# Issue order and pacing of the weight and activation loads, with one more staging buffer and adjusted SBUF padding

A Trainium2 kernel in Tile, reviewed for correctness before it was run.

## The reference

~~~python
import jax, jax.numpy as jnp
from jax import lax
import numpy as np
D_MODEL = 2048
BATCH = 1
SEQ = 256
DEPTH = 1
D_CONV = D_MODEL // 2
CONV_GROUPS = 16
CONV_WIDTH = 3
D_ATTN = D_MODEL - D_CONV
N_HEADS = 8
HEAD_DIM = D_ATTN // N_HEADS
D_MIX = D_CONV + D_ATTN
D_IN = 4 * D_CONV + 4 * D_ATTN
MOBA_BLOCK = 256
MOBA_TOPK = 3
Q_CHUNK = 64
EPS = 1e-6
kernel_name = "hymba_conv_moba_hybrid"
def rms_norm(x, gain):
    xf = x.astype(jnp.float32)
    y = xf * lax.rsqrt(jnp.mean(xf * xf, axis=-1, keepdims=True) + EPS)
    return (y * gain.astype(jnp.float32)).astype(x.dtype)
def short_gated_conv(h, b_gate, c_gate, conv_w):
    seq = h.shape[1]
    u = c_gate * h
    u_pad = jnp.pad(u, ((0, 0), (CONV_WIDTH - 1, 0), (0, 0)))
    conv = u_pad[:, 0:seq] * conv_w[0]
    for tap in range(1, CONV_WIDTH):
        conv = conv + u_pad[:, tap:tap + seq] * conv_w[tap]
    return b_gate * conv
def moba_attention(q, k, v):
    bsz, n_heads, seq, hd = q.shape
    n_blocks = -(-seq // MOBA_BLOCK)
    pad = n_blocks * MOBA_BLOCK - seq
    k_pad = jnp.pad(k, ((0, 0), (0, 0), (0, pad), (0, 0)))
    v_pad = jnp.pad(v, ((0, 0), (0, 0), (0, pad), (0, 0)))
    k_blocks = k_pad.reshape(bsz, n_heads, n_blocks, MOBA_BLOCK, hd)
    v_blocks = v_pad.reshape(bsz, n_heads, n_blocks, MOBA_BLOCK, hd)
    k_mean = jnp.mean(k_blocks.astype(jnp.float32), axis=3)
    k_sel = min(MOBA_TOPK, n_blocks)
    scale = hd ** -0.5
    n_chunks = seq // Q_CHUNK
    q_chunks = q.reshape(bsz, n_heads, n_chunks, Q_CHUNK, hd).transpose(2, 0, 1, 3, 4)
    b_idx = jnp.arange(bsz)[:, None, None]
    h_idx = jnp.arange(n_heads)[None, :, None]
    block_ids = jnp.arange(n_blocks)
    slot_ids = jnp.arange(k_sel)
    key_offsets = jnp.arange(MOBA_BLOCK)
    def chunk_fn(args):
        ci, q_blk = args
        start = ci * Q_CHUNK
        own = start // MOBA_BLOCK
        q_pos = start + jnp.arange(Q_CHUNK)
        gate = jnp.einsum('bhqd,bhnd->bhqn', q_blk.astype(jnp.float32), k_mean)
        gate = jnp.where(block_ids < own, gate, -jnp.inf)
        _, sel = lax.top_k(gate, k_sel)
        sel_valid = slot_ids < own
        k_own = lax.dynamic_index_in_dim(k_blocks, own, axis=2, keepdims=False)
        v_own = lax.dynamic_index_in_dim(v_blocks, own, axis=2, keepdims=False)
        s_own = jnp.einsum('bhqd,bhkd->bhqk', q_blk, k_own).astype(jnp.float32) * scale
        k_pos = own * MOBA_BLOCK + key_offsets
        s_own = jnp.where(k_pos[None, :] <= q_pos[:, None], s_own, -jnp.inf)
        scores = []
        for slot in range(k_sel):
            k_g = k_blocks[b_idx, h_idx, sel[..., slot]]
            s = jnp.einsum('bhqd,bhqkd->bhqk', q_blk, k_g).astype(jnp.float32) * scale
            scores.append(jnp.where(sel_valid[slot], s, -jnp.inf))
        scores.append(s_own)
        probs = jax.nn.softmax(jnp.concatenate(scores, axis=-1), axis=-1).astype(v.dtype)
        out = jnp.einsum('bhqk,bhkd->bhqd', probs[..., k_sel * MOBA_BLOCK:], v_own)
        for slot in range(k_sel):
            v_g = v_blocks[b_idx, h_idx, sel[..., slot]]
            p_slot = probs[..., slot * MOBA_BLOCK:(slot + 1) * MOBA_BLOCK]
            out = out + jnp.einsum('bhqk,bhqkd->bhqd', p_slot, v_g)
        return out.astype(q.dtype)
    outs = lax.map(chunk_fn, (jnp.arange(n_chunks), q_chunks))
    return outs.transpose(1, 2, 0, 3, 4).reshape(bsz, n_heads, seq, hd)
def setup_inputs(seed: int = 0) -> dict:
    key = jax.random.key(seed)
    ks = jax.random.split(key, 9)
    x = jax.random.normal(ks[0], (BATCH, SEQ, D_MODEL), jnp.float32)
    norm_gain = 1.0 + 0.1 * jax.random.normal(ks[1], (DEPTH, D_MODEL), jnp.float32)
    w_in = jax.random.normal(ks[2], (DEPTH, D_MODEL, D_IN), jnp.float32) * D_MODEL ** -0.5
    conv_w = jax.random.normal(ks[3], (DEPTH, CONV_WIDTH, D_CONV), jnp.float32) * CONV_WIDTH ** -0.5
    q_norm_gain = 1.0 + 0.1 * jax.random.normal(ks[4], (DEPTH, HEAD_DIM), jnp.float32)
    k_norm_gain = 1.0 + 0.1 * jax.random.normal(ks[5], (DEPTH, HEAD_DIM), jnp.float32)
    conv_out_gain = 1.0 + 0.1 * jax.random.normal(ks[6], (DEPTH, D_CONV), jnp.float32)
    attn_out_gain = 1.0 + 0.1 * jax.random.normal(ks[7], (DEPTH, D_ATTN), jnp.float32)
    w_out = jax.random.normal(ks[8], (DEPTH, D_MIX, D_MODEL), jnp.float32) * D_MIX ** -0.5
    return {"x": x, "norm_gain": norm_gain, "w_in": w_in, "conv_w": conv_w,
            "q_norm_gain": q_norm_gain, "k_norm_gain": k_norm_gain,
            "conv_out_gain": conv_out_gain, "attn_out_gain": attn_out_gain, "w_out": w_out}
def reference(x, norm_gain, w_in, conv_w, q_norm_gain, k_norm_gain, conv_out_gain, attn_out_gain, w_out):
    bsz, seq, _ = x.shape
    split_points = [D_CONV, 2 * D_CONV, 3 * D_CONV, 4 * D_CONV,
                    4 * D_CONV + D_ATTN, 4 * D_CONV + 2 * D_ATTN, 4 * D_CONV + 3 * D_ATTN]
    for layer in range(DEPTH):
        h = rms_norm(x, norm_gain[layer])
        proj = jnp.einsum('bsd,de->bse', h, w_in[layer])
        h_conv, b_gate, c_gate, z_conv, q, k, v, z_attn = jnp.split(proj, split_points, axis=-1)
        y_conv = short_gated_conv(h_conv, b_gate, c_gate, conv_w[layer])
        y_conv = rms_norm(y_conv, conv_out_gain[layer]) * jax.nn.silu(z_conv)
        q = rms_norm(q.reshape(bsz, seq, N_HEADS, HEAD_DIM), q_norm_gain[layer]).transpose(0, 2, 1, 3)
        k = rms_norm(k.reshape(bsz, seq, N_HEADS, HEAD_DIM), k_norm_gain[layer]).transpose(0, 2, 1, 3)
        v = v.reshape(bsz, seq, N_HEADS, HEAD_DIM).transpose(0, 2, 1, 3)
        y_attn = moba_attention(q, k, v).transpose(0, 2, 1, 3).reshape(bsz, seq, D_ATTN)
        y_attn = rms_norm(y_attn, attn_out_gain[layer]) * jax.nn.silu(z_attn)
        y = jnp.concatenate([y_conv, y_attn], axis=-1)
        x = x + jnp.einsum('bse,ed->bsd', y, w_out[layer])
    return x
_drawn_inputs = setup_inputs
def setup_inputs(seed=0):
    import zlib
    import numpy as np
    out = dict(_drawn_inputs(seed))
    spreads = {}
    factors = {}
    for name, (base, spread) in spreads.items():
        noise = np.random.default_rng([zlib.crc32(name.encode()), seed]).standard_normal(out[name].shape)
        drawn = base * np.exp(spread * noise) if base else spread * noise
        out[name] = __import__('jax').numpy.asarray(drawn.astype(out[name].dtype))
    for name, factor in factors.items():
        out[name] = (out[name] * factor).astype(out[name].dtype)
    return out
~~~

## The kernel before

This version passed the check below.

~~~python
from contextlib import ExitStack
import numpy as np
import concourse.bass as bass
import concourse.tile as tile
from concourse import mybir
from concourse._compat import with_exitstack
from concourse.masks import make_identity
F32 = mybir.dt.float32
FR = mybir.dt.float32r
BF16 = mybir.dt.bfloat16
AF = mybir.ActivationFunctionType
OP = mybir.AluOpType
AX = mybir.AxisListType
P = 128
SEQ = 256
NT = SEQ // P
DM = 2048
KT = DM // P
DG = 1024
CW = 512
HD = 128
NH = DG // HD
HPC = CW // HD
GW = 2 * P
NG = DG // GW
GPT = GW // P
EPS = 1e-6
MASKED = -3.0e38
A_ORDER = [(name, c) for c in range(DG // CW) for name in "qkv"]
B_ORDER = [("a", g) for g in range(NG)] + [(name, g) for g in range(NG) for name in "hcbz"]
FIRST = {name: n * DG for n, name in enumerate("hbczqkva")}
G_Q, G_K, G_C, G_A, C_W = 0, 1, 2, 10, 18
NPAR = C_W + 3 * DG // P
LEAD = 3
LOADS = LEAD + 3
SINGLE = 4
NWARM = 10
SHIFT, UNSHIFTED = 16, (3, KT // 2)
@with_exitstack
def hybrid_layer(ctx: ExitStack, tc: tile.TileContext, xT, x, w_a, w_b, w_out, par, out):
    nc = tc.nc
    cst = ctx.enter_context(tc.tile_pool(name="cst", bufs=1))
    wp = ctx.enter_context(tc.tile_pool(name="wp", bufs=LEAD + 2))
    tp = ctx.enter_context(tc.tile_pool(name="tp", bufs=1))
    ps = ctx.enter_context(tc.tile_pool(name="ps", bufs=1, space=bass.MemoryType.PSUM))
    ctx.enter_context(tc.manual_schedule())
    def t2k(shape=(CW,)):
        n = int(np.prod(shape))
        t = tp.tile([P, CW + 64], F32, name="t2k", bufs=12)[:, :n]
        return t.rearrange("p (a b) -> p a b", a=shape[0]) if len(shape) > 1 else t
    def aux():
        return ps.tile([P, CW], F32, name="aux", bufs=4)
    cst.tile([P, 224], F32, name="pad_front")
    xs = cst.tile([P, KT, 2, SEQ], FR, name="xs")
    yh = cst.tile([P, KT, SEQ], FR, name="yh")
    yl = cst.tile([P, KT, SEQ], FR, name="yl")
    prm = cst.tile([P, NPAR], F32, name="prm")
    warm = cst.tile([P, P], BF16, name="warm")
    nc.vector.memset(warm, 0.0)
    a = aux()
    for i in range(NWARM):
        nc.tensor.matmul(a.rearrange("p (a b) -> p a b", b=P), warm, warm[:, None, :].to_broadcast([P, CW // P, P]),
                         start=i == 0, stop=i == NWARM - 1)
    spark = cst.tile([P, 1], F32, name="spark")
    neg_half = cst.tile([P, NT * HPC], F32, name="neg_half")
    nc.gpsimd.memset(neg_half, -0.5)
    cst.tile([P, 16], F32, name="pad_ones")
    ones = cst.tile([P, P], FR, name="ones")
    nc.vector.tensor_scalar(ones, warm, 1.0, None, op0=OP.add)
    ident = cst.tile([P, P], F32, name="ident")
    make_identity(nc, ident)
    msk = cst.tile([P, 3, P], F32, name="msk")
    nc.gpsimd.memset(msk, 0.0)
    for b in (0, 2):
        nc.gpsimd.affine_select(out=msk[:, b], in_=msk[:, b], compare_op=OP.is_ge, fill=MASKED, base=0,
                                pattern=[[-1, P]], channel_multiplier=1)
    todo = {}
    def at(slot, f, *args):
        todo.setdefault(slot, []).append((f, args))
    def then(slot, f, g, *args):
        r = f(*args)
        at(slot, g, *args, r)
    def by_parts(acc, stationary, moving, first, last):
        (sh, sl), (mh, ml) = stationary, moving
        nc.tensor.matmul(acc, sh, mh, start=first, stop=False)
        nc.tensor.matmul(acc, sh, ml, start=False, stop=False)
        nc.tensor.matmul(acc, sl, mh, start=False, stop=last)
    def rsqrt(dst, ms):
        nc.gpsimd.tensor_tensor(dst, ms, neg_half[:, :ms.shape[-1]], op=OP.pow)
    sums = {}
    def add_squares(key, src):
        sq = tp.tile([P, CW], F32, name="sq", bufs=2)
        nc.scalar.activation(sq.rearrange("p (a t) -> p a t", a=2), src, AF.Square)
        if key not in sums:
            s = sums[key] = cst.tile([P, SEQ], F32, name="sums_" + key)
            nc.vector.tensor_add(s, sq[:, :SEQ], sq[:, SEQ:])
        else:
            for i in range(2):
                nc.vector.tensor_add(sums[key], sums[key], sq[:, i * SEQ:(i + 1) * SEQ])
    def split_rows(src):
        hi, lo = (tp.tile([P, SEQ], FR, name=n, bufs=1) for n in ("row_h", "row_l"))
        nc.scalar.activation(hi, src, AF.Copy)
        nc.vector.tensor_tensor(lo, src, hi.bitcast(F32), op=OP.subtract)
        return hi, lo
    def partition_sums(hi, lo):
        a = aux()
        nc.tensor.matmul(a[:, :SEQ], ones, hi, start=True, stop=False)
        nc.tensor.matmul(a[:, :SEQ], ones, lo, start=False, stop=True)
        return a
    def by_token(dst, a):
        for t in range(NT):
            d = tp.tile([P, P], F32, name="diag", bufs=2)
            nc.vector.tensor_tensor_reduce(out=d, in0=a[:, t * P:(t + 1) * P], in1=ident, scale=1.0, scalar=0.0,
                                           op0=OP.mult, op1=OP.add, accum_out=dst[:, t:t + 1])
    def token_sums(slot, key, f):
        def summed(a):
            ms = tp.tile([P, NT], F32, name="ms_t", bufs=2)
            by_token(ms, a)
            f(ms)
        at(slot, lambda: at(slot + 2, lambda hl=split_rows(sums[key]): at(slot + 3, summed, partition_sums(*hl))))
    x_raw = {}
    def load_xT(k, n):
        if k % 2 == 0:
            x_raw[k // 2] = t2k((2, SEQ + 1))
        (nc.sync if k else nc.scalar).dma_start(x_raw[k // 2][:, k % 2:k % 2 + n], xT[:, k:k + n])
        if k == 0:
            nc.scalar.activation(spark, warm[:, :1], AF.Copy)
    def split_x(k):
        src, g = x_raw[k // 2][:, k % 2, :SEQ], x_raw[k // 2][:, k % 2, SEQ:]
        nc.scalar.activation(xs[:, k, 0], src, AF.Copy, scale=g)
        nc.vector.scalar_tensor_tensor(xs[:, k, 1], src, g, xs[:, k, 0].bitcast(F32), op0=OP.mult, op1=OP.subtract)
    rx = cst.tile([P, NT], F32, name="rx")
    rxb = cst.tile([P, SEQ], F32, name="rxb")
    rx2b = cst.tile([P, SEQ], F32, name="rx2b")
    def x_rms(ms):
        nc.vector.tensor_scalar(ms, ms, 1.0 / DM, EPS, op0=OP.mult, op1=OP.add)
        rsqrt(rx, ms)
    def x_diagonal():
        d = t2k((SEQ,))
        for t in range(NT):
            nc.vector.tensor_scalar(d[:, t * P:(t + 1) * P], ident, rx[:, t:t + 1], None, op0=OP.mult)
        return d
    def x_rowed(a):
        nc.scalar.activation(rxb, a[:, :SEQ], AF.Copy)
        nc.scalar.activation(rx2b, a[:, :SEQ], AF.Square)
    qk_0, v_sb, sq, ssq_h, r_h, qn = {}, {}, {}, {}, {}, {}
    oT = cst.tile([P, NH, SEQ], F32, name="oT")
    scale = HD ** -0.5
    def head_squares(key, t, acc):
        sq[key, t] = tp.tile([P, HPC, HD], F32, name="sq", bufs=2)
        nc.scalar.activation(sq[key, t], acc, AF.Square)
    def head_sums(key):
        ssq_h[key] = tp.tile([P, NT, HPC], F32, name="ssq", bufs=2)
        for t in range(NT):
            nc.vector.tensor_reduce(ssq_h[key][:, t], sq.pop((key, t)), axis=AX.X, op=OP.add)
    def head_rms(key):
        ssq = ssq_h[key]
        for t in range(NT):
            nc.vector.tensor_scalar(ssq[:, t], ssq[:, t], rx[:, t:t + 1], rx[:, t:t + 1], op0=OP.mult, op1=OP.mult)
        r_h[key] = tp.tile([P, NT, HPC], F32, name="r", bufs=2)
        ms = tp.tile([P, NT * HPC], F32, name="ms", bufs=2)
        nc.vector.tensor_scalar(ms, ssq.rearrange("p t h -> p (t h)"), 1.0 / HD, EPS, op0=OP.mult, op1=OP.add)
        rsqrt(r_h[key].rearrange("p t h -> p (t h)"), ms)
    def head_norm(key, t, acc):
        f = tp.tile([P, HPC], F32, name="f", bufs=2)
        nc.vector.tensor_scalar(f, r_h[key][:, t], rx[:, t:t + 1], None, op0=OP.mult)
        qn[key, t] = t2k((HPC, HD))
        nc.vector.tensor_mul(qn[key, t], acc.rearrange("p (h d) -> p h d", h=HPC),
                             f[:, :, None].to_broadcast([P, HPC, HD]))
    def head_transposes(key, t, col):
        a = aux()
        for i in range(HPC):
            nc.tensor.transpose(a[:, i * P:(i + 1) * P], qn[key, t][:, i], ident)
        return a
    def k_parts(c):
        return (y[:, c * HPC:(c + 1) * HPC] for y in (yh, yl))
    def q1_parts(c):
        n = HPC * P // SEQ
        return (y[:, KT // 2 + c * n:KT // 2 + (c + 1) * n].rearrange("p a (b t) -> p (a b) t", t=P) for y in (yh, yl))
    def head_transposed(key, t, col, a):
        (name, c), src, g = key, a.rearrange("d (h t) -> d h t", h=HPC), prm[:, col:col + 1]
        if t == 0:
            qk_0[key] = tp.tile([P, HPC, P], F32, name="qk_0", bufs=4)
            nc.scalar.activation(qk_0[key], src, AF.Copy, scale=g)
        if name == "k":
            hi, lo = (y[:, :, t * P:(t + 1) * P] for y in k_parts(c))
        elif t == 1:
            hi, lo = q1_parts(c)
        else:
            return
        nc.scalar.activation(hi, src, AF.Copy, scale=g)
        nc.vector.scalar_tensor_tensor(lo, src, g, hi.bitcast(F32), op0=OP.mult, op1=OP.subtract)
    sc, mx, pr, pT, den = {}, {}, {}, {}, {}
    def scores(h):
        c, i = divmod(h, HPC)
        a = sc[h] = aux()
        nc.tensor.matmul(a[:, :P], qk_0["q", c][:, i], qk_0["k", c][:, i], start=True, stop=True)
        by_parts(a[:, P:3 * P], [q[:, i] for q in q1_parts(c)], [k[:, i] for k in k_parts(c)], True, True)
    parts = ((0, slice(0, P)), (1, slice(P, 3 * P)))
    def mask(h):
        s = pr[h] = tp.tile([P, 3 * P], F32, name="s", bufs=3)
        mx[h] = tp.tile([P, NT], F32, name="mx", bufs=2)
        m = msk.rearrange("p b k -> p (b k)")
        for t, sl in parts:
            nc.vector.tensor_tensor_reduce(out=s[:, sl], in0=sc[h][:, sl], in1=m[:, sl], scale=-scale, scalar=3.0e38,
                                           op0=OP.add, op1=OP.min, accum_out=mx[h][:, t:t + 1])
    def exponent(h):
        p = tp.tile([P, 3 * P], F32, name="p", bufs=3)
        den[h] = tp.tile([P, NT], F32, name="den", bufs=2)
        for t, sl in parts:
            nc.scalar.activation(p[:, sl], pr[h][:, sl], AF.Exp, scale=-1.0, bias=mx[h][:, t:t + 1],
                                 accum_out=den[h][:, t:t + 1])
        pr[h] = p
    def normalize(h):
        rden = tp.tile([P, NT], F32, name="rden", bufs=2)
        nc.vector.reciprocal(rden, den[h])
        for t, sl in parts:
            nc.vector.tensor_scalar(pr[h][:, sl], pr[h][:, sl], rden[:, t:t + 1], None, op0=OP.mult)
    def p_transposes(h):
        a = pT[h] = aux()
        for b in range(3):
            nc.tensor.transpose(a[:, b * P:(b + 1) * P], pr[h][:, b * P:(b + 1) * P], ident)
    def p_transposed(h):
        a, (hi, lo) = pT[h], (tp.tile([P, SEQ], FR, name=n, bufs=2) for n in ("pTh", "pTl"))
        p1 = tp.tile([P, P], F32, name="pT1", bufs=2)
        pT[h] = hi, lo, p1
        nc.scalar.activation(hi, a[:, :SEQ], AF.Copy)
        nc.vector.tensor_tensor(lo, a[:, :SEQ], hi.bitcast(F32), op=OP.subtract)
        nc.scalar.activation(p1, a[:, SEQ:3 * P], AF.Copy)
    def attend(h):
        c, i = divmod(h, HPC)
        a = sc[h] = aux()
        vh, vl, v1 = (v[:, i * HD:(i + 1) * HD] for v in v_sb[c])
        hi, lo, p1 = pT[h]
        by_parts(a[:, :SEQ], (vh, vl), (hi, lo), True, False)
        nc.tensor.matmul(a[:, P:SEQ], v1, p1, start=False, stop=True)
    def attended(h):
        nc.scalar.activation(oT[:, h], sc[h][:, :SEQ], AF.Copy)
    def split_y(y, kt, col):
        for i in range(GPT):
            src, g = y[:, i], prm[:, col + i:col + i + 1]
            nc.scalar.activation(yh[:, kt + i], src, AF.Copy, scale=g)
            nc.vector.scalar_tensor_tensor(yl[:, kt + i], src, g, yh[:, kt + i].bitcast(F32),
                                           op0=OP.mult, op1=OP.subtract)
    r_a = cst.tile([P, NT], F32, name="r_a")
    r_c = cst.tile([P, NT], F32, name="r_c")
    cst.tile([P, 88], F32, name="pad_end")
    def a_rms(ms):
        nc.vector.tensor_scalar(ms, ms, 1.0 / DG, EPS, op0=OP.mult, op1=OP.add)
        rsqrt(r_a, ms)
    def c_rms(ms):
        nc.vector.tensor_mul(ms, ms, rx)
        nc.vector.tensor_mul(ms, ms, rx)
        nc.vector.tensor_scalar(ms, ms, 1.0 / DG, EPS, op0=OP.mult, op1=OP.add)
        rsqrt(r_c, ms)
    def c_rms2():
        nc.vector.tensor_mul(r_c, r_c, rx)
    h_sb, u_sb, cv, yc, z_sb = {}, {}, {}, {}, {}
    def by_channel(rows):
        return rows[:, None, :].to_broadcast([P, GPT, SEQ])
    def added(acc):
        d = t2k((GPT, SEQ))
        nc.scalar.activation(d, acc[:, :, SEQ:], AF.Copy)
        nc.vector.tensor_add(d, acc[:, :, :SEQ], d)
        return d
    def h_done(g, acc):
        h_sb[g] = added(acc)
    def h_scaled(g):
        nc.vector.tensor_mul(h_sb[g], h_sb[g], by_channel(rx2b))
    def c_done(g, acc):
        u_sb[g] = added(acc)
        nc.vector.tensor_mul(u_sb[g], u_sb[g], h_sb[g])
    def conv(g):
        cv[g] = t2k((GPT, SEQ))
        for i in range(GPT):
            w = [prm[:, C_W + tap * (DG // P) + g * GPT + i:][:, :1] for tap in range(3)]
            nc.scalar.activation(cv[g][:, i], u_sb[g][:, i], AF.Copy, scale=w[2])
            for s in (1, 2):
                d = cv[g][:, i, s:]
                nc.vector.scalar_tensor_tensor(d, u_sb[g][:, i, :SEQ - s], w[2 - s], d, op0=OP.mult, op1=OP.add)
    def b_done(g, acc):
        yc[g] = added(acc)
        nc.vector.tensor_mul(yc[g], yc[g], cv[g])
    def z_done(g, acc):
        z_sb[g] = added(acc)
        nc.vector.tensor_mul(z_sb[g], z_sb[g], by_channel(rxb))
    def z_silu(g):
        nc.scalar.activation(z_sb[g], z_sb[g], AF.Silu)
    def z_gate(g, o, kt, col):
        y = z_sb[g]
        nc.vector.tensor_mul(y, y, o)
        split_y(y, kt + g * GPT, col + g * GPT)
    def v_done(c, t, acc):
        r = rx[:, t:t + 1]
        if t == 0:
            hi, lo = v_sb[c] = [tp.tile([P, CW], FR, name=n, bufs=2) for n in ("vh", "vl")]
            nc.scalar.activation(hi, acc, AF.Copy, scale=r)
            nc.vector.scalar_tensor_tensor(lo, acc, r, hi.bitcast(F32), op0=OP.mult, op1=OP.subtract)
        else:
            v_sb[c].append(tp.tile([P, CW], F32, name="v1", bufs=2))
            nc.scalar.activation(v_sb[c][2], acc, AF.Copy, scale=r)
    def finish_a(name, c, acc, e):
        key, col = (name, c), G_Q if name == "q" else G_K
        late = X_RMS if (name, c) == A_ORDER[0] else 0
        for t in range(NT):
            if name == "v":
                at(e + 1, v_done, c, t, acc[:, t])
            else:
                at(e + 1, head_squares, key, t, acc[:, t])
                at(max(e + 4 + t, late + 2 ), head_norm, key, t, acc[:, t])
                at(max(e + 6, late + 4) + t, then, max(e + 7, late + 5) + t, head_transposes, head_transposed, key, t, col)
        if name != "v":
            at(e + 2, head_sums, key)
            at(max(e + 2, late + 1), head_rms, key)
            return
        for i in range(HPC):
            h, b = c * HPC + i, e + 2 + 2 * i
            for d, f in enumerate((scores, mask, exponent, normalize, p_transposes, p_transposed, attend, attended)):
                at(b + d, f, h)
    def finish_b(name, g, acc, e):
        if name == "a":
            at(e + 1, z_done, g, acc)
            at(e + 2, z_silu, g)
            at(A_DONE + 2 * g, lambda: z_gate(g, oT[:, g * GPT:(g + 1) * GPT], KT // 2, G_A))
        elif name == "h":
            at(e + 1, h_done, g, acc)
            at(e + 2, h_scaled, g)
        elif name == "c":
            at(e + 1, c_done, g, acc)
            at(e + 2, conv, g)
        elif name == "b":
            at(e + 1, b_done, g, acc)
            at(e + 2, lambda: add_squares("c", yc[g]))
        else:
            at(e + 1, z_done, g, acc)
            at(e + 2, z_silu, g)
            at(e + 3, lambda: z_gate(g, yc[g], 0, G_C))
    units = [("A", n, w_a[n], KT) for n in range(len(A_ORDER))] + [("B", n, w_b[n], KT) for n in range(len(B_ORDER))]
    units += [("Y", (n, k), w_out[n, :, k:k + KT // 2], KT // 2) for k in (KT // 2, 0) for n in range(DM // CW)]
    pieces = []
    for kind, n, w, kts in units:
        pk, cols = (4, GW) if kind == "B" else (2, CW)
        pieces += [(kind, n, w[:, k:k + pk], k, k + pk == kts, pk, cols) for k in range(0, kts, pk)]
    raws, ws = {}, {}
    def load(j):
        if j >= len(pieces):
            return
        _, _, src, _, _, pk, cols = pieces[j]
        raw = raws[j] = wp.tile([P, pk, cols], F32, name="raw", bufs=LEAD)
        if j < SINGLE:
            for i in range(2):
                if j == 0 or i == 0:
                    load_xT(2 * j + i, 1 if j == 0 else 2)
                nc.sync.dma_start(raw[:, i:i + 1], src[:, i:i + 1])
            return
        if j == SINGLE:
            nc.sync.dma_start(prm, par)
        if j < KT // 2:
            load_xT(2 * j, 2)
        nc.sync.dma_start(raw, src)
    def split(j):
        if j >= len(pieces):
            return
        raw = raws.pop(j)
        kind, n, _, k, _, pk, _ = pieces[j]
        shift = SHIFT if kind == "B" and (n, k) != UNSHIFTED else 0
        wh, wl = (wp.tile([P, 2 * CW + 64], FR, name=m)[:, o:o + 2 * CW].rearrange("p (k c) -> p k c", k=pk)
                  for m, o in (("wh", shift), ("wl", 0)))
        ws[j] = (wh, wl)
        if j < SINGLE:
            for i in range(2):
                if j + i == 0:
                    nc.vector.tensor_copy(wh[:, i], raw[:, i])
                else:
                    nc.scalar.activation(wh[:, i], raw[:, i], AF.Copy)
                nc.vector.tensor_tensor(wl[:, i], raw[:, i], wh[:, i].bitcast(F32), op=OP.subtract)
                split_x(2 * j + i)
            return
        if j < KT // 2:
            for i in range(2):
                split_x(2 * j + i)
        nc.scalar.activation(wh, raw, AF.Copy)
        nc.vector.tensor_tensor(wl, raw, wh.bitcast(F32), op=OP.subtract)
    def by_chan(acc, k, w, i, first, last):
        for b in range(GPT):
            wh, wl = (a[:, i, b * P:(b + 1) * P] for a in w)
            nc.tensor.matmul(acc[:, b], wh, xs[:, k].rearrange("p s t -> p (s t)"), start=first, stop=False)
            nc.tensor.matmul(acc[:, b, :SEQ], wl, xs[:, k, 0], start=False, stop=last)
    res = {}
    def load_res(n):
        for t in range(NT):
            r = res[n, t] = t2k()
            nc.sync.dma_start(r, x[t * P:(t + 1) * P, n * CW:(n + 1) * CW])
    def gather(n, t, acc, r, cols=slice(0, CW)):
        d = res[n, t][:, cols]
        nc.vector.scalar_tensor_tensor(d, acc, r[:, t:t + 1], d, op0=OP.mult, op1=OP.add)
    def store(n, t, eng, cols=slice(0, CW)):
        eng.dma_start(out[t * P:(t + 1) * P, n * CW + cols.start:n * CW + cols.stop], res[n, t][:, cols])
    ends = {}
    for j, (kind, n, _, _, last, _, _) in enumerate(pieces):
        if last:
            ends[kind, n] = j
    for j in range(KT // 2):
        at(j + 1, lambda j=j: add_squares("x", x_raw[j][:, :, :SEQ]))
    X_RMS = KT // 2 + 4
    token_sums(X_RMS - 3, "x", x_rms)
    e1 = ends["A", 2]
    at(e1, lambda: at(e1 + 1, lambda hl=split_rows(x_diagonal()): at(e1 + 2, x_rowed, partition_sums(*hl))))
    A_DONE = max(ends["A", len(A_ORDER) - 1] + 18, ends["B", NG - 1] + 3)
    for g in range(NG):
        at(ends["A", len(A_ORDER) - 1] + 12 + 2 * g, lambda g=g: add_squares("a", oT[:, g * GPT:(g + 1) * GPT]))
    e = ends["B", len(B_ORDER) - 2]
    token_sums(e, "a", a_rms)
    token_sums(e + 3, "c", c_rms)
    at(e + 7, c_rms2)
    for j in range(LOADS):
        load(j)
    for j in range(LEAD):
        split(j)
    acc = None
    for j, (kind, n, _, k, last, pk, _) in enumerate(pieces):
        load(j + LOADS)
        split(j + LEAD)
        if k == 0:
            acc = ps.tile([P, 2, CW], F32, name="acc", bufs=2)
        w = ws.pop(j)
        if kind == "B":
            for i in range(pk):
                by_chan(acc, k + i, w, i, k + i == 0, last and i == pk - 1)
            if last:
                finish_b(*B_ORDER[n], acc, j)
        elif kind == "A":
            for i in range(pk):
                if j < SINGLE:
                    for n, (s, m) in enumerate(((0, 0), (0, 1), (1, 0))):
                        for t in range(NT):
                            nc.tensor.matmul(acc[:, t], xs[:, k + i, s, t * P:(t + 1) * P], w[m][:, i],
                                             start=k + i == 0 and n == 0, stop=False)
                    continue
                for t in range(NT):
                    tok = slice(t * P, (t + 1) * P)
                    by_parts(acc[:, t], [xs[:, k + i, s, tok] for s in range(2)], [a[:, i] for a in w], k + i == 0,
                             last and i == pk - 1)
            if last:
                finish_a(*A_ORDER[n], acc, j)
        else:
            n, k0 = n
            tail = k0 == 0 and n == DM // CW - 1
            if tail and k == 0:
                acc = {(t, c): aux() for t in range(NT) for c in range(1 + t)}
            if k0 and k == 0:
                at(j, load_res, n)
            if not tail:
                order = [(i, t, slice(0, CW), acc[:, t]) for i in range(pk) for t in range(NT)]
            else:
                order = [(i, t, slice(c * CW // (1 + t), (c + 1) * CW // (1 + t)), acc[t, c][:, :CW // (1 + t)])
                         for t, c in acc for i in range(pk)]
            for i, t, c, ac in order:
                tok = slice(t * P, (t + 1) * P)
                by_parts(ac, [y[:, k0 + k + i, tok] for y in (yh, yl)], [a[:, i, c] for a in w], k + i == 0,
                         last and i == pk - 1)
                if tail and last and i == pk - 1:
                    gather(n, t, ac, r_c, c)
                    store(n, t, nc.sync, c)
            if last and not tail:
                for t in range(NT):
                    at(j + 1, gather, n, t, acc[:, t], r_a if k0 else r_c)
                    if not k0:
                        at(j + 1, store, n, t, nc.gpsimd)
        for f, args in todo.pop(j, ()):
            f(*args)
    assert not todo, sorted(todo)
def kernel(**inputs):
    import concourse.bacc as bacc
    from concourse.bass_utils import run_bass_kernel_spmd
    a = {n: np.asarray(v) for n, v in inputs.items()}
    x = np.ascontiguousarray(a["x"][0])
    def columns(w, firsts, width):
        w = w.reshape(KT, P, -1)
        return np.ascontiguousarray(np.stack([w[:, :, f:f + width].transpose(1, 0, 2) for f in firsts]))
    def by_partition(v):
        return v.reshape(-1, P).T
    par = np.ascontiguousarray(np.concatenate(
        [by_partition(a[n][0]) for n in ("q_norm_gain", "k_norm_gain", "conv_out_gain", "attn_out_gain")]
        + [by_partition(a["conv_w"][0, tap]) for tap in range(3)], axis=1))
    arrays = {
        "xT": np.ascontiguousarray(np.concatenate([x.reshape(SEQ, KT, P).transpose(2, 1, 0),
                                                   by_partition(a["norm_gain"][0])[:, :, None]], axis=2)),
        "x": x,
        "w_a": columns(a["w_in"][0], [FIRST[name] + c * CW for name, c in A_ORDER], CW),
        "w_b": columns(a["w_in"][0], [FIRST[name] + g * GW for name, g in B_ORDER], GW),
        "w_out": columns(a["w_out"][0], range(0, DM, CW), CW),
        "par": par,
    }
    nc = bacc.Bacc("TRN2", target_bir_lowering=False, num_devices=1)
    args = [nc.dram_tensor(f"in_{n}_dram", v.shape, mybir.dt.from_np(v.dtype), kind="ExternalInput").ap()
            for n, v in arrays.items()]
    o = nc.dram_tensor("out_dram", (SEQ, DM), F32, kind="ExternalOutput").ap()
    with tile.TileContext(nc) as tc:
        hybrid_layer(tc, *args, o)
    r = run_bass_kernel_spmd(nc, [{f"in_{n}_dram": v for n, v in arrays.items()}], core_ids=[0])
    return r.results[0]["out_dram"].reshape(1, SEQ, DM)
~~~

## The change

The opening loads are issued in a staggered order. Only the first two weight pieces are queued at once, piece 2 is queued inside `split(0)`, and each later piece is queued by the split of the piece `LEAD` places before it. A one-element VectorE memset on the later `x_raw` tiles holds their DMAs back until VectorE reaches that point, so the first pieces get the DMA engines to themselves. The raw staging tag grows from three to four slots so that a load never waits on the split just before it, and `pad_front` shrinks to make room.

~~~diff
--- before.py
+++ after.py
@@ -31,9 +31,8 @@
 FIRST = {name: n * DG for n, name in enumerate("hbczqkva")}
 G_Q, G_K, G_C, G_A, C_W = 0, 1, 2, 10, 18
 NPAR = C_W + 3 * DG // P
 LEAD = 3
-LOADS = LEAD + 3
 SINGLE = 4
 NWARM = 10
 SHIFT, UNSHIFTED = 16, (3, KT // 2)
 @with_exitstack
@@ -49,9 +48,9 @@
         t = tp.tile([P, CW + 64], F32, name="t2k", bufs=12)[:, :n]
         return t.rearrange("p (a b) -> p a b", a=shape[0]) if len(shape) > 1 else t
     def aux():
         return ps.tile([P, CW], F32, name="aux", bufs=4)
-    cst.tile([P, 224], F32, name="pad_front")
+    cst.tile([P, 32], F32, name="pad_front")
     xs = cst.tile([P, KT, 2, SEQ], FR, name="xs")
     yh = cst.tile([P, KT, SEQ], FR, name="yh")
     yl = cst.tile([P, KT, SEQ], FR, name="yl")
     prm = cst.tile([P, NPAR], F32, name="prm")
@@ -121,8 +120,10 @@
     x_raw = {}
     def load_xT(k, n):
         if k % 2 == 0:
             x_raw[k // 2] = t2k((2, SEQ + 1))
+            if k > 2:
+                nc.vector.memset(x_raw[k // 2][:, 0, :1], 0.0)
         (nc.sync if k else nc.scalar).dma_start(x_raw[k // 2][:, k % 2:k % 2 + n], xT[:, k:k + n])
         if k == 0:
             nc.scalar.activation(spark, warm[:, :1], AF.Copy)
     def split_x(k):
@@ -345,9 +346,9 @@
     def load(j):
         if j >= len(pieces):
             return
         _, _, src, _, _, pk, cols = pieces[j]
-        raw = raws[j] = wp.tile([P, pk, cols], F32, name="raw", bufs=LEAD)
+        raw = raws[j] = wp.tile([P, pk, cols], F32, name="raw", bufs=LEAD + 1)
         if j < SINGLE:
             for i in range(2):
                 if j == 0 or i == 0:
                     load_xT(2 * j + i, 1 if j == 0 else 2)
@@ -374,14 +375,18 @@
                 else:
                     nc.scalar.activation(wh[:, i], raw[:, i], AF.Copy)
                 nc.vector.tensor_tensor(wl[:, i], raw[:, i], wh[:, i].bitcast(F32), op=OP.subtract)
                 split_x(2 * j + i)
+                if j + i == 0:
+                    load(2)
+            load(j + LEAD)
             return
         if j < KT // 2:
             for i in range(2):
                 split_x(2 * j + i)
         nc.scalar.activation(wh, raw, AF.Copy)
         nc.vector.tensor_tensor(wl, raw, wh.bitcast(F32), op=OP.subtract)
+        load(j + LEAD)
     def by_chan(acc, k, w, i, first, last):
         for b in range(GPT):
             wh, wl = (a[:, i, b * P:(b + 1) * P] for a in w)
             nc.tensor.matmul(acc[:, b], wh, xs[:, k].rearrange("p s t -> p (s t)"), start=first, stop=False)
@@ -412,15 +417,14 @@
     e = ends["B", len(B_ORDER) - 2]
     token_sums(e, "a", a_rms)
     token_sums(e + 3, "c", c_rms)
     at(e + 7, c_rms2)
-    for j in range(LOADS):
+    for j in range(2):
         load(j)
     for j in range(LEAD):
         split(j)
     acc = None
     for j, (kind, n, _, k, last, pk, _) in enumerate(pieces):
-        load(j + LOADS)
         split(j + LEAD)
         if k == 0:
             acc = ps.tile([P, 2, CW], F32, name="acc", bufs=2)
         w = ws.pop(j)
~~~

## The check

The check is the build for the chip, then a run in the instruction-level simulator with its race detector on. The run must end, and the outputs must be finite and agree with the reference within bounds. The ways it can end:

A. it passes
B. a data race: two accesses to the same memory (SBUF, PSUM or DRAM) that nothing orders, a PSUM bank conflict among them
C. a semaphore race: a wait that different increments can meet, or an increment or clear that is not ordered with a wait and can change what the wait sees
D. deadlock or hang: instructions wait on each other for ever, whether the build finds the cycle, the simulator stops, or the run times out
E. NaN or inf turns up in an output or on the way
F. wrong values: finite, but they differ from the reference by more than the check allows
G. a read of memory that was never written or still holds another tile's data, or an access out of bounds
H. the build refuses the kernel: no space, an operand or instruction that the hardware rules do not allow, or a check of the builder such as low-precision accumulation
I. the chip stops the program with an error

## The review, before the run

**Load coverage.** The prologue calls `load(0)` and `load(1)`. `split(0)` calls `load(2)` in its first inner trip, because `j + i == 0` holds only there, and `load(3)` at its end. `split(1)` and `split(2)` bring 4 and 5, and main trip j runs `split(j + 3)`, which calls `load(j + 6)`. Every piece is loaded once. `raws.pop(j)` always follows its load, since `raws[j]` for j ≥ 3 is made in `split(j - 3)`. The early return for `j < SINGLE` has its own `load(j + LEAD)`. Past the end, `load` returns. No use of `LOADS` is left.

**Raw slots.** There are four slots, so raw j+6 takes the slot of raw j+2. That tile's readers (the ScalarE copy and the VectorE subtract) are already emitted in `split(j + 2)`. The live set after `load(j + 6)` is j+3 to j+6, exactly four. The old code asked for raw 3 before `split(0)` with three slots and still built, so the new order is easier on the slots.

**The new memset.** `nc.vector.memset(x_raw[k // 2][:, 0, :1], 0.0)` runs for k = 4, 6, …, 14. It is the first write of the tile, and the DMA then overwrites both rows of 257 elements, so the zero never reaches a reader. Tile tracks this write-after-write pair, so the sync queue waits on VectorE. The shape [P, 1] at fp32 is legal.

**Possible cycle between sync and VectorE.** The x DMA for k = 4 waits for a memset that follows the `j + i == 0` work. That work needs only the first xT and raw transfers, which were issued earlier. The memset for k = 6 follows all of `split(0)`, which needs only load 0. Each later memset follows a split whose data was queued earlier on sync. Every wait points backward, so no cycle forms.

**t2k slots.** The eight `x_raw` tiles are all created by main trip 1, before any other `t2k` user. `head_norm` starts at slot 14 and `x_diagonal` at slot 23. With 12 slots no memset can block on a slot. The order of `load_res` against the weight loads is as before: `load(j + 6)`, then the `todo` entries of trip j.

**Late reads of x.** `add_squares("x", x_raw[j]…)` runs at slot j+1, while `load(j)` is emitted at trip j−6 or in the prologue. `prm` is loaded with piece 4, long before its first use as a gain.

**SBUF space, the least trusted place.** This count rounds each slot to 32 bytes per partition.
- `cst`: 83,328 before, 82,560 now (`pad_front` falls from 896 to 128).
- `wp`: raw 4 × 4,096, wh and wl 5 × 4,352 each, together 59,904.
- `tp`: t2k 27,648, sq 4,096, rows 2,048, diag 1,024, small tiles 512, qk_0 8,192, s and p 9,216, pTh/pTl/pT1 5,120, vh/vl/v1 12,288, together 70,144.
- Total: 212,608, against 208 KiB = 212,992 usable according to the Trainium skill's SBUF page.

It fits with 384 bytes to spare. Without the smaller pad it would be 213,376 and would not fit. A few small builder constants still fit in the rest. Rounding to 128 bytes would overflow, but a 352-byte `pad_end` and a 64-byte `pad_ones` only make sense with finer rounding.

**Unchanged.** PSUM tags and banks, the start/stop flags, the wh and wl rotation with five slots, masks, softmax and all arithmetic are untouched. Only addresses and timing move, so the values are the same.

Chances: A 0.90, B 0.01, C 0.01, D 0.02, E 0.005, F 0.01, G 0.01, H 0.03, I 0.005.

Forecast: A

## The result

The version passed the check. It also gave the right result on a Trainium2 chip.

## An earlier try

An earlier version of this change was refused by the build:

~~~text
ValueError: Not enough space for pool "tp" with 68.5 kb per partition, max_allocated=0 in MemoryType.SB. There was 67.96875 kb per partition left
  Pool allocated at kernel.py:43
  line 504, in kernel: hybrid_layer(tc, *args, o)
~~~

From that version to this one:

~~~diff
--- before.py
+++ after.py
@@ -49,7 +49,7 @@
         return t.rearrange("p (a b) -> p a b", a=shape[0]) if len(shape) > 1 else t
     def aux():
         return ps.tile([P, CW], F32, name="aux", bufs=4)
-    cst.tile([P, 224], F32, name="pad_front")
+    cst.tile([P, 32], F32, name="pad_front")
     xs = cst.tile([P, KT, 2, SEQ], FR, name="xs")
     yh = cst.tile([P, KT, SEQ], FR, name="yh")
     yl = cst.tile([P, KT, SEQ], FR, name="yl")
~~~

## Which parts matter

Each of these was run through the same check:

- the change without its part at lines 35 to 35 (from `LOADS = LEAD + 3`) of the kernel before: passed the check
- the change without its part at lines 53 to 53 (from `cst.tile([P, 224], F32, name="pad_front")`) of the kernel before: was refused by the build ("ValueError: Not enough space for pool "tp" with 68.5 kb per partition, max_allocated=0 in MemoryType.SB. There was 67.96875 kb per partition left /   Pool allocated at kernel.py:43 /   line 504, in kernel: hybrid_layer(tc, *args, o)")
- the change without its part at lines 125 to 349 (from `(nc.sync if k else nc.scalar).dma_start(x_raw[k // 2][:, k % 2:k % 2 +`) of the kernel before: passed the check

## Why

The change can break in three places: SBUF space, the order of loads against splits, and the memset in front of the x DMA.

**Space.** This place is settled by runs. The fourth `raw` slot costs 2 × 512 × 4 = 4,096 bytes per partition. With the pad still at `cst.tile([P, 224], F32, name="pad_front")` the build refused the kernel: pool "tp" needs 68.5 kb and 67.96875 kb is left, a shortage of 544 bytes. Shrinking the pad from 224 to 32 elements frees 768 bytes, which leaves 224. The earlier try and the run without the pad part fail with the same message, so the smaller pad is needed as long as the fourth slot is there.

**Load order.** The prologue issues pieces 0 and 1. `split(0)` issues piece 2 through `if j + i == 0:` and piece 3 through `load(j + LEAD)`. `split(1)` and `split(2)` issue pieces 4 and 5. Main trip j runs `split(j + LEAD)`, which issues piece j + 6. Each piece is therefore loaded once and before its `raws.pop(j)`. Had the `load(j + LEAD)` before the early `return` been forgotten, `split(3)` in trip 0 would pop a key that does not exist (not run). The DMA order on the sync queue is the old one, since `split` issues no other DMA.

**Raw slots.** A load asks for its slot only after the readers of the slot's earlier tile are in the code. With four slots, piece j + 6 takes the slot of piece j + 2. With three it takes the slot of piece j + 3, whose ScalarE copy and VectorE subtract stand just above the load. The run that left out lines 125 to 349 takes away both the memset and the fourth slot, and it passed. Neither is needed for correctness.

**The memset.** It runs for even k from 4 to 14, where `load_xT` is always called with n = 2. The DMA that follows therefore writes both rows of 257 elements, and the zero in `[:, 0, :1]` is overwritten. The line stands before the `dma_start`, and Tile orders the two writes; the race detector found nothing. Placed after the DMA, it would zero one x value per partition in each of these tiles (not run).

**Waits.** The sync queue now also waits on VectorE for x DMAs. The x DMA for k = 4, in `load(2)`, waits for a memset that stands after the first inner trip of `split(0)`. That trip needs the first x and raw transfers of `load(0)`, queued earlier. The memset for k = 6 stands at the end of `split(0)`, which also needs only `load(0)`. Each wait points to earlier code, so no cycle closes. A load moved behind the split of its own piece would leave `raws.pop(j)` without its key (not run).

**t2k slots.** The eight `x_raw` tiles all exist by main trip 1, where `split(4)` calls `load(7)`. The next user, `head_norm`, starts at slot 14. With 12 slots, no memset waits for one.

Leaving the `LOADS` constant in place also passed, since nothing reads it any more.

The evidence does not settle whether the new order is faster, since no timing is shown. No run takes out the moved `load` calls alone. The memset and the fourth slot were left out only together.

## On a chip

This version also gave the right result on a Trainium2 chip, so for correctness little is left open beyond timings that this run did not meet. The pacing by the memset depends on real DMA timing, and nothing shown measures it. The Trainium skill's DMA page says that nothing short of the full semaphore count of 16 shows that all data has landed; here Tile places those waits.

## The review in hindsight

The forecast was right, and the deciding step was the space count. The review's 70,144 bytes for `tp` is exactly the 68.5 kb of the tool message. It also said rightly that "Without the smaller pad it would be 213,376 and would not fit", and that rounding to 128 bytes could not be how the slots are counted.

One number was off. "It fits with 384 bytes to spare" is too generous: the message gives a shortage of 544 bytes with the old pad, so 224 bytes remain with the new one. Against the 208 KiB that the review took as usable, some 160 bytes are missing that the kernel's own tile lines do not show. The review allowed for "A few small builder constants" but did not put a figure on them. A pad cut of only about 400 bytes would have passed its count and failed the build.

The review also called the raw live set "exactly four". By then the readers of piece j + 3 are already emitted, so three slots are enough, as the run without lines 125 to 349 shows. This did not touch the verdict.

The trace of `load(2)`, the memset's place before its DMA and the backward-pointing waits held up.

## What to carry to other kernels

When a change adds a buffer, count every pool per partition with its slots, and keep some bytes back for memory that the kernel's lines do not show. Here 544 bytes decided between a refusal and a pass, and the room left was 160 bytes less than the count from the code gave. When loads move behind the work that frees their slots, list each piece's load and its use by trip, and check that each wait points to earlier code. For a write that exists only to hold back a DMA, check that it stands before that DMA and is ordered with it, that the DMA overwrites all of it, and that nothing in front of the write waits for that DMA.
